# A change to a kernel

A Trainium2 kernel in Tile. Each change is traced through the code before it is run; then its result is given, and at the end why.

## The inputs

From the reference program:

~~~python
D_MODEL = 1024
BATCH = 1
SEQ = 4096
DEPTH = 1
CHUNK = 64
D_MIX = D_MODEL
SB_WIDTH = D_MIX // 2
SB_HEADS = 8
SB_HEAD_DIM = SB_WIDTH // SB_HEADS
SB_BLOCK = 128
HG_WIDTH = D_MIX - SB_WIDTH
HG_EXPAND = 128
HG_HEADS = HG_WIDTH // HG_EXPAND
PLE_DIM = 256
N_GROUPS = 4
EXPERTS_PER_GROUP = 8
N_EXPERTS = N_GROUPS * EXPERTS_PER_GROUP
TOP_K = 2
D_EXPERT = D_MODEL // 2
EPS = 1e-6
IN_COLS = 3 * SB_WIDTH + 4 * HG_WIDTH
kernel_name = "hymba_sb_hgrn2_hmoe_ple"
_drawn_inputs = setup_inputs
def setup_inputs(seed: int = 0) -> dict:
    key = jax.random.key(seed)
    ks = jax.random.split(key, 20)
    f32 = jnp.float32
    def nrm(k, shape, scale):
        return jax.random.normal(k, shape, f32) * scale
    def gain(k, shape):
        return 1.0 + 0.01 * jax.random.normal(k, shape, f32)
    return {
        "x": nrm(ks[0], (BATCH, SEQ, D_MODEL), 1.0),
        "p": nrm(ks[1], (DEPTH, BATCH, SEQ, PLE_DIM), 1.0),
        "attn_norm_w": gain(ks[2], (DEPTH, D_MODEL)),
        "w_in": nrm(ks[3], (DEPTH, D_MODEL, IN_COLS), D_MODEL ** -0.5),
        "sb_norm_w": gain(ks[4], (DEPTH, SB_WIDTH)),
        "hg_lower_bounds": nrm(ks[5], (DEPTH + 1, HG_WIDTH), 0.5),
        "hg_norm_w": gain(ks[6], (DEPTH, HG_WIDTH)),
        "w_out": nrm(ks[7], (DEPTH, D_MIX, D_MODEL), D_MIX ** -0.5),
        "ffn_norm_w": gain(ks[8], (DEPTH, D_MODEL)),
        "w_group_router": nrm(ks[9], (DEPTH, D_MODEL, N_GROUPS), D_MODEL ** -0.5),
        "b_group_router": nrm(ks[10], (DEPTH, N_GROUPS), 0.01),
        "w_expert_router": nrm(ks[11], (DEPTH, D_MODEL, N_EXPERTS), D_MODEL ** -0.5),
        "b_expert_router": nrm(ks[12], (DEPTH, N_EXPERTS), 0.01),
        "w_exp_gate": nrm(ks[13], (DEPTH, N_EXPERTS, D_MODEL, D_EXPERT), D_MODEL ** -0.5),
        "w_exp_up": nrm(ks[14], (DEPTH, N_EXPERTS, D_MODEL, D_EXPERT), D_MODEL ** -0.5),
        "w_exp_down": nrm(ks[15], (DEPTH, N_EXPERTS, D_EXPERT, D_MODEL), D_EXPERT ** -0.5),
        "ple_norm_w": gain(ks[16], (DEPTH, D_MODEL)),
        "w_ple_proj": nrm(ks[17], (DEPTH, PLE_DIM, D_MODEL), PLE_DIM ** -0.5),
        "w_ple_gate": nrm(ks[18], (DEPTH, D_MODEL, D_MODEL), D_MODEL ** -0.5),
        "final_norm_w": gain(ks[19], (D_MODEL,)),
    }
def setup_inputs(seed=0):
    import zlib
    import numpy as np
    out = dict(_drawn_inputs(seed))
    spreads = {}
    factors = {'attn_norm_w': 3.569,
     'sb_norm_w': 14.101,
     'hg_norm_w': 6.247,
     'ffn_norm_w': 3.826,
     'b_group_router': 5.013,
     'b_expert_router': 13.23,
     'ple_norm_w': 64.0,
     'final_norm_w': 32.209}
    for name, (base, spread) in spreads.items():
        noise = np.random.default_rng([zlib.crc32(name.encode()), seed]).standard_normal(out[name].shape)
        drawn = base * np.exp(spread * noise) if base else spread * noise
        out[name] = __import__('jax').numpy.asarray(drawn.astype(out[name].dtype))
    for name, factor in factors.items():
        out[name] = (out[name] * factor).astype(out[name].dtype)
    return out
~~~

## The kernel

This version passes the check below. Parts that the changes do not touch are left out, as marked.

~~~python
from contextlib import ExitStack
import concourse.bass as bass
import concourse.tile as tile
from concourse import mybir
from concourse.masks import make_identity
F32 = mybir.dt.float32
F32R = mybir.dt.float32r
BF = mybir.dt.bfloat16
I32 = mybir.dt.int32
U8 = mybir.dt.uint8
AF = mybir.ActivationFunctionType
OP = mybir.AluOpType
# ... lines 13 to 18 left out
P = 128
# ... lines 20 to 26 left out
    def tile(self, *a, **k):
        return self.next().tile(*a, **k)
# ... lines 29 to 31 left out
def weave(main, *sides):
    ev = [((i + 0.5) / len(main), 0, i, f) for i, f in enumerate(main)]
    for j, side in enumerate(sides):
        if isinstance(side, list):
            ev += [(at, j + 1, i, f) for i, (at, f) in enumerate(side)]
            continue
        st, lo, hi = side
        ev += [(lo + (hi - lo) * (i + 0.5) / len(st), j + 1, i, f) for i, f in enumerate(st)]
# ... lines 40 to 55 left out
CH = 256
NCH = T // CH
BPC = CH // P
LEV = [1, 2, 4, 8, 16, 32, 64]
NH, HD = 8, 64
# ... lines 61 to 75 left out
class Weights:
# ... lines 77 to 79 left out
    def steps(self, key, cols, scale, raws=None):
# ... lines 81 to 100 left out
        if raws:
            for k0, raw in zip(ks, raws):
# ... lines 103 to 105 left out
def mix_phase(tc, nc, x, anw, w_in, lbd, mix, qd, kd, vd, atd, C, flag, wp, atp, next_weights, filler):
    with tc.tile_pool(name="gw", bufs=1) as gw, tc.tile_pool(name="r4", bufs=3) as r4p, \
            tc.tile_pool(name="l6", bufs=2) as l6, tc.tile_pool(name="l4", bufs=2) as l4, \
            tc.tile_pool(name="v2", bufs=6) as v2, tc.tile_pool(name="tm", bufs=2) as tm, \
            tc.tile_pool(name="sm", bufs=1) as sm, \
            tc.tile_pool(name="pj", bufs=2, space=PSUM) as pj, tc.tile_pool(name="ptp", bufs=2, space=PSUM) as ptp, \
            tc.tile_pool(name="pz", bufs=2, space=PSUM) as pz, tc.tile_pool(name="po", bufs=2, space=PSUM) as po:
# ... lines 113 to 115 left out
        X, AT = {}, {}
# ... lines 117 to 122 left out
        def prep(c):
            st = {}
            def stat():
                ms = sm.tile([P, BPC], F32, name="xms", tag="xms")
                at = halves(atp)
                junk = at[1].rearrange("p k t -> p (k t)")
# ... lines 129 to 135 left out
                AT[c] = at
            def tr(g):
# ... lines 138 to 142 left out
                tag = "on" if c else ("on", "a", "sn", "sp")[g]
                f = tm.tile([P, 2, CH], F32, name=tag, tag=tag, bufs=3 if tag == "a" else None)
# ... lines 145 to 152 left out
        def atload(c):
            st = {}
            def get(g):
                st[g] = tm.tile([P, 2, CH], F32, name="a", tag="a", bufs=3)
# ... lines 157 to 169 left out
        for hp in range(2):
            for n, c0 in (("qf", 1536), ("ig", 2560)):
                cols[n + str(hp)] = [wv[:, :, c0 + 512 * j + 256 * hp:c0 + 512 * j + 256 * hp + 256] for j in range(2)]
# ... lines 173 to 189 left out
        before = gw.tile([P, 2, P], BF, name="amask")
# ... lines 191 to 202 left out
        def level_mask(B, j=None):
            n = 64 // B
            mf = tm.tile([P, 512], F32, name="on", tag="on")[:, 0:64]
# ... lines 206 to 236 left out
        def tok_major(at, wkey, b, part):
# ... lines 238 to 241 left out
            group(ps[0], (lambda k: at[0][:, k, s], lambda k: at[1][:, k, s]),
                  (lambda k: h[:, k, :], lambda k: l[:, k, :]), 2 * part, 2 * part + 2)
            return ps[0]
        def col_major(at, wkey, j, part):
# ... lines 246 to 250 left out
            group(o, (lambda k: h[:, k, s], lambda k: l[:, k, s]),
                  (lambda k: at[0][:, k, :], lambda k: at[1][:, k, :]), 4 * part, 4 * part + 4)
            return o
        def proj_a(c):
            at = AT[c]
            def vv(b, part):
                o = tok_major(at, "v", b, part)
# ... lines 258 to 269 left out
            def qk(key, pr, part):
                if key == "k" and pr == 0 and part == 0:
                    begin()
                o = col_major(at, key, pr, part)
# ... lines 274 to 281 left out
                cs = slice(c * CH, (c + 1) * CH)
                nc.sync.dma_start(kd.rearrange("(r p) t -> p r t", p=P)[:, :, cs], kT[c][:, :, P:])
                nc.sync.dma_start(qd.rearrange("(r p) t -> p r t", p=P)[:, :, cs], qT[c])
            return st + [fin]
        def attn(c):
            S = {}
            def zz(h):
                pr = h // 2
                for j in range(2):
                    S["z", h + j] = pz.tile([P, 2, 256], F32, name="z", tag="z")
                for b in range(BPC):
                    for j in range(2):
                        lo = j * HD
                        nc.tensor.matmul(S["z", h + j][:, b, :], qT[c][lo:lo + HD, pr, b * P:(b + 1) * P],
                                         kT[c][lo:lo + HD, pr, b * P:b * P + 256], start=True, stop=True)
            def sig(h):
                zf = S["z", h].rearrange("p a b -> p (a b)")
                sn = tm.tile([P, 512], F32, name="sn", tag="sn")
                sp = tm.tile([P, 512], F32, name="sp", tag="sp")
                nc.scalar.activation(sn, zf, AF.Sigmoid, scale=-0.125)
                nc.scalar.activation(sp, zf, AF.Sigmoid, scale=0.125)
                pt = pms[h % 2]
                nc.vector.tensor_tensor_scan(pt[:, 511::-1], sn[:, ::-1], rst.rearrange("p a b -> p (a b)")[:, ::-1], 1.0,
                                             op0=OP.mult, op1=OP.max)
                a = tm.tile([P, 512], F32, name="a", tag="a", bufs=3)
                nc.gpsimd.tensor_tensor(a, sp, pt[:, 1:513], op=OP.mult)
                nc.vector.tensor_copy(pcar[:, c, h, :], pt[:, 0:512].rearrange("p (a b) -> p a b", a=BPC)[:, :, 0])
                S[h] = a
            def tt(h):
                pt = ptp.tile([P, 4, P], F32, name="aT", tag="tp")
                for j in range(4):
                    nc.tensor.transpose(pt[:, j, :], S[h][:, j * P:(j + 1) * P], C["id"])
                t = tm.tile([P, 4, P], F32, name="aTs", tag="aTs", bufs=1)
                nc.vector.tensor_tensor(t.rearrange("p (b w) t -> p b w t", w=2), pt.rearrange("p (b w) t -> p b w t", w=2),
                                        before.rearrange("p (o w) t -> p o w t", o=1).broadcast_to([P, 2, 2, P]), op=OP.mult)
                S[h, "t"] = t
            def avm(h):
                if h == 0:
                    for b in range(BPC):
                        S["o", b] = po.tile([P, 512], F32, name="o", tag="o")
                for b in range(BPC):
                    o = S["o", b][:, h * HD:(h + 1) * HD]
                    i = c * BPC + b
                    nc.tensor.matmul(o, S[h, "t"][:, 2 * b, :], vt[i - 1][:, h * HD:(h + 1) * HD], start=True, stop=False)
                    nc.tensor.matmul(o, S[h, "t"][:, 2 * b + 1, :], vt[i][:, h * HD:(h + 1) * HD], start=False, stop=True)
            def ostat():
                ms = sm.tile([P, BPC, NH], F32, name="oms", tag="oms")
                for b in range(BPC):
                    sq = tm.tile([P, 512], F32, name="on", tag="on")
                    nc.scalar.activation(sq, S["o", b], AF.Square)
                    nc.vector.tensor_reduce(ms[:, b, :], sq.rearrange("p (h d) -> p h d", h=NH), axis=AX.X, op=OP.add)
                S["ms"] = ms
            def onorm():
                S["r"] = sm.tile([P, BPC * NH], F32, name="ors", tag="ors")
                rsqrt_newton(nc, sm, S["r"], S["ms"].rearrange("p b h -> p (b h)"), 1.0 / HD, EPS, "onr")
            def oput(b):
                i = c * BPC + b
                on = tm.tile([P, NH, HD], F32, name="on", tag="on")
                nc.vector.tensor_tensor(on, S["o", b].rearrange("p (h d) -> p h d", h=NH),
                                        S["r"][:, b * NH:(b + 1) * NH].rearrange("p (h o) -> p h o", o=1).broadcast_to([P, NH, HD]),
                                        op=OP.mult)
                nc.sync.dma_start(mix[i * P:(i + 1) * P, 0:512], on.rearrange("p h d -> p (h d)"))
            def stage(h):
                if h < NH:
                    if h % 2 == 0:
                        zz(h)
                    sig(h)
                if 2 <= h <= NH + 1:
                    tt(h - 2)
                if h >= 3:
                    avm(h - 3)
            n = NH + 3
            st = [(0.85 * (h + 0.5) / n, lambda h=h: stage(h)) for h in range(n)]
            return st + [(0.87, ostat), (0.9, onorm)] + [(0.94 + 0.03 * b, lambda b=b: oput(b)) for b in range(BPC)]
        Q = {}
        def proj_b(hp, c):
            at = AT[c]
            key = (hp, c)
            Q[key] = {}
            def ig(b, part):
# ... lines 362 to 371 stand in the diff
                u = l4.tile([P, 2, 2, CH], F32, name="kq", tag="l4")
                Q[key].update(f=t[:, 0], q=t[:, 1], S=t[:, 2].rearrange("p h (c t) -> p (h c) t", t=P), kh=u[:, 0], qg=u[:, 1])
            def qf(j, h, part):
                if j == 1 and h == 0 and part == 0:
                    begin()
                o = col_major(at, f"qf{hp}", 2 * j + h, part)
                if part == 1:
                    q = Q[key]
                    hh = 2 * hp + h
                    sg = tm.tile([P, 512], F32, name="sp", tag="sp")[:, 0:CH]
                    nc.scalar.activation(sg, o, AF.Sigmoid)
                    if j == 1:
                        f = q["f"][:, h, :]
                        nc.gpsimd.tensor_scalar(f, sg, oml[:, hh:hh + 1], lb[:, hh:hh + 1], op0=OP.mult, op1=OP.add)
                        nc.gpsimd.tensor_scalar(q["kh"][:, h, :], f, -1.0, 1.0, op0=OP.mult, op1=OP.add)
                    else:
                        nc.vector.tensor_tensor(q["q"][:, h, :], o, sg, op=OP.mult)
                        nc.gpsimd.tensor_tensor(q["qg"][:, h, :], q["q"][:, h, :], q["f"][:, h, :], op=OP.mult)
            st = [lambda j=j, h=h, part=part: qf(j, h, part) for j in (1, 0) for h in range(2) for part in range(2)]
            return st + [lambda b=b, part=part: ig(b, part) for b in range(BPC) for part in range(4)]
        def rec(hp, c):
            key = (hp, c)
            q = Q[key]
            S = {}
            G = 2 * BPC
            def gs(t):
                return t.rearrange("p h (c t) -> p (h c) t", t=P)
            def parts(li):
                t = tm.tile([P, 512], F32, name="aTs", tag="aTs", bufs=1)
                n = 512
                if li < 0:
                    nc.vector.tensor_tensor(t, q["kh"].rearrange("p h t -> p (h t)"), q["q"].rearrange("p h t -> p (h t)"), op=OP.mult)
                elif li == 0:
                    n = 256
                    k, v = (w.rearrange("p h (n two) -> p (h n) two", two=2) for w in (q["kh"], q["qg"]))
                    nc.vector.tensor_tensor(t[:, 0:n], k[:, :, 0], v[:, :, 1], op=OP.mult)
                else:
                    k, v = (w.rearrange("p h (n two b) -> p (h n) two b", two=2, b=2) for w in (q["kh"], q["qg"]))
# ... lines 410 to 416 stand in the diff
            def narrow(li):
                h, l = S["p", li]
                n = h.shape[1]
                d = pz.tile([P, 512], F32, name="dg", tag="z")[:, 0:n]
                nc.tensor.matmul(d, C["onesr"], h, start=True, stop=False)
                nc.tensor.matmul(d, C["onesr"], l, start=False, stop=True)
                if li < 0:
                    nc.vector.tensor_tensor(q["S"], d.rearrange("p (g t) -> p g t", t=P),
                                            C["id"].rearrange("p (o t) -> p o t", o=1).broadcast_to([P, G, P]), op=OP.mult)
                    return
                B = LEV[li]
                sv = q["S"].rearrange("p g (n two b) -> p (g n) two b", two=2, b=B)[:, :, 1, :]
                for j in range(li + 1):
                    nc.vector.copy_predicated(sv, masks[li + j].rearrange("p g (n b) -> p (g n) b", b=B),
                                              d[:, j * 256:(j + 1) * 256].rearrange("p (n b) -> p n b", b=B))
            def grow(li):
                B = LEV[li]
                N2 = 2 * CH // (2 * B)
                tv = q["f"].rearrange("p h (n two b) -> p (h n) two b", two=2, b=B)[:, :, :, 0]
                qf = q["qg"].rearrange("p h (n two b) -> p (h n) two b", two=2, b=B)
                kf = q["kh"].rearrange("p h (n two b) -> p (h n) two b", two=2, b=B)
                nc.vector.tensor_tensor(qf[:, :, 1, :], qf[:, :, 1, :], tv[:, :, 0:1].broadcast_to([P, N2, B]), op=OP.mult)
                nc.gpsimd.tensor_tensor(kf[:, :, 0, :], kf[:, :, 0, :], tv[:, :, 1:2].broadcast_to([P, N2, B]), op=OP.mult)
                if li < 6:
                    nc.vector.tensor_tensor(tv[:, :, 0], tv[:, :, 0], tv[:, :, 1], op=OP.mult)
                else:
                    S["T"] = sm.tile([P, N2], F32, name="hT", tag="hT")
                    nc.vector.tensor_tensor(S["T"], tv[:, :, 0], tv[:, :, 1], op=OP.mult)
            def lev(li):
                B = LEV[li]
                n = 64 // B
                d = pz.tile([P, 2 * G, n, B], F32, name="lev", tag="z")[:, 0:G]
                qv = q["qg"].rearrange("p h (c n two b) -> p (h c) n two b", two=2, b=B, n=n)
                M = P if li < 6 else 64
                for g in range(G):
                    nc.tensor.matmul(d[0:M, g, :, :], gs(q["kh"])[:, g, 0:M], qv[:, g, :, 1, :], start=True, stop=True)
                grow(li)
                sv = q["S"].rearrange("p g (n two b) -> p (g n) two b", two=2, b=B)
                if li == 6:
                    nc.vector.tensor_copy(sv[0:M, :, 1, :], d[0:M].rearrange("p g n b -> p (g n) b"))
                    return
                nc.vector.copy_predicated(sv[:, :, 1, :], masks[li + 1].rearrange("p g (n b) -> p (g n) b", b=B),
                                          d.rearrange("p g n b -> p (g n) b"))
            def khT():
                pt = ptp.tile([P, G, P], F32, name="khT", tag="tp")
                for g in range(G):
                    nc.tensor.transpose(pt[:, g, :], gs(q["kh"])[:, g, :], C["id"])
                S["kt"] = tm.tile([P, G, P], F32, name="a", tag="a", bufs=3)
                nc.scalar.activation(S["kt"], pt, AF.Copy)
            def out(j):
                if j == 0:
                    S["o"] = po.tile([P, BPC, 2, P], F32, name="o", tag="o")
                o = S["o"]
                u = pz.tile([P, 4, P], F32, name="u", tag="z")
                for h in range(2):
                    v = Q[key, "v", j][:, h * P:(h + 1) * P]
                    g = h * BPC + j
                    nc.tensor.matmul(o[:, j, h, :], q["S"][:, g, :], v, start=True, stop=False)
                    nc.tensor.matmul(u[:, h, :], S["kt"][:, g, :], v, start=True, stop=True)
                    nc.tensor.matmul(o[:, j, h, :], gs(q["qg"])[:, g, :], state[:, 2 * hp + h, :], start=False, stop=True)
                for h in range(2):
                    g = h * BPC + j
                    nc.vector.scalar_tensor_tensor(state[:, 2 * hp + h, :], state[:, 2 * hp + h, :], S["T"][:, g:g + 1],
                                                   u[:, h, :], op0=OP.mult, op1=OP.add)
            def norm1():
                sq = tm.tile([P, 512], F32, name="on", tag="on")
                nc.scalar.activation(sq, S["o"].rearrange("p a b c -> p (a b c)"), AF.Square)
                ms = sm.tile([P, 4], F32, name="hms", tag="hms")
                nc.vector.tensor_reduce(ms, sq.rearrange("p (a d) -> p a d", a=4), axis=AX.X, op=OP.add)
                S["r"] = sm.tile([P, 4], F32, name="hrs", tag="hrs")
                rsqrt_newton(nc, sm, S["r"], ms, 1.0 / P, EPS, "hnr")
            def norm2():
                on = tm.tile([P, BPC, 2, P], F32, name="on", tag="on")
                nc.vector.tensor_tensor(on.rearrange("p a b c -> p (a b) c"), S["o"].rearrange("p a b c -> p (a b) c"),
                                        S["r"].rearrange("p (h o) -> p h o", o=1).broadcast_to([P, 4, P]), op=OP.mult)
                for j in range(BPC):
                    onf = on[:, j].rearrange("p b c -> p (b c)")
                    nc.gpsimd.tensor_tensor(onf, onf, Q[key, "v", j][:, 256:512], op=OP.mult)
# ... lines 495 to 503 stand in the diff
            pmx = sm.tile([P, 1], F32, name="pmx")
            nc.vector.tensor_reduce(pmx, pcar.rearrange("p a b c -> p (a b c)"), axis=AX.X, op=OP.max)
            pt = ptp.tile([P, P], F32, name="pmt", tag="tp")
            nc.tensor.transpose(pt[0:1, :], pmx, C["id"])
            nc.vector.tensor_reduce(pmx[0:1, :], pt[0:1, :], axis=AX.X, op=OP.max)
            nc.vector.tensor_scalar(flag, pmx[0:1, :], 0.0, None, op0=OP.is_gt)
        jobs = [("A", 0, c) for c in range(NCH)] + [("B", hp, c) for hp in range(2) for c in range(NCH)]
        def spread(st, lo, hi):
            return [(lo + (hi - lo) * (i + 0.5) / len(st), f) for i, f in enumerate(st)]
        last = NCH - 1
        late, behind = [], []
        for i, (kind, hp, c) in enumerate(jobs):
            sides = [behind]
            main = proj_a(c) if kind == "A" else proj_b(hp, c)
            if kind == "A":
                behind = attn(c)
            else:
                now, behind = rec(hp, c)
                sides.append(now)
            if not i:
                sides.append(spread(W.steps("q", cols["q"], nw), 0.02, 0.35))
            if i + 1 < len(jobs):
                nk, _, n_c = jobs[i + 1]
                if nk == "A":
                    sides.append(prep(n_c))
                    if n_c + 1 < NCH:
                        sides.append([(0.99, lambda n_c=n_c: xload(n_c + 1))])
                else:
                    sides.append(atload(n_c))
            if (kind, c) == ("A", last):
                sides.append(spread(W.steps("qf0", cols["qf0"], nw), 0.36, 0.62))
                sides.append(spread(W.steps("ig0", cols["ig0"], nw), 0.7, 0.99))
            if (kind, c) == ("A", 3):
                sides.append([(0.1 + 0.1 * i, lambda m=m: level_mask(*m)) for i, m in enumerate([(1,), (2, 0), (2, 1), (4,), (8,), (16,), (32,)])] + [(0.9, lower_bounds)])
            if (kind, hp, c) == ("B", 0, 1):
                sides.append([(0.9, final_flag)])
            if (kind, hp, c) == ("B", 0, 8):
                sides.append(spread(W.steps("qf1", cols["qf1"], nw), 0.1, 0.9))
            if (kind, hp, c) == ("B", 0, last):
                sides.append(spread(W.steps("ig1", cols["ig1"], nw), 0.55, 0.99))
            if (kind, hp, c) == ("B", 1, 8):
                sides.append(spread(next_weights(W, 0), 0.1, 0.9))
            if (kind, hp, c) == ("B", 1, last):
                sides.append(spread(next_weights(W, 1), 0.5, 0.85))
            if (kind, hp, c) == ("B", 1, last):
                em, chunks = filler
                em.inside(halves(atp))
                em.new["pt"] = lambda: ptp.tile([P, 2, 256], F32, name="ftp", tag="tp")
                em.new["pe"] = lambda: pj.tile([P, 512], F32, name="fpe", tag="pj")
                turn = iter(["sn", "sp"] * T)
                em.new["o"] = lambda: (lambda n: tm.tile([P, 512], F32, name=n, tag=n))(next(turn))
                first, fs = em.steps(chunks)
                sides.append([(0.3, first), (0.88, lambda: late.extend(em.weights(
                    lambda: r4p.tile([P, D], F32, name="raw", tag="r4"))))])
            weave(main, *sides)
        pre = halves(atp)[0].rearrange("p k t -> p (k t)").bitcast(F32)
        pre = [pre[:, b * D:(b + 1) * D] for b in range(BPC)]
        for b in range(BPC):
            nc.sync.dma_start(pre[b], mix[b * P:(b + 1) * P, :])
        mT = wp.tile([P, KC, 512], F32R, name="W", tag="W")
        ew = wp.tile([P, KC, 512], F32R, name="W", tag="W").rearrange("p (a k j) n -> p a k (j n)", a=2, k=2)
        for f in late:
            f(ew)
        weave(fs, [(0.8 * i / len(behind), f) for i, (_, f) in enumerate(behind)])
        return W, mT, pre
def phase_a_general(tc, nc, mix, qd, kd, vd, C, R, first):
    flag = nc.values_load(R["aflag"][0:1, 0:1], min_val=0, max_val=1)
    with tc.If(flag > 0):
        with tc.For_i(0, T // P, 1) as iv, tc.tile_pool(name="gw", bufs=1) as gw, tc.tile_pool(name="gs", bufs=2) as gs, \
                tc.tile_pool(name="gp", bufs=2, space=PSUM) as gp:
            msk = gw.tile([P, P], BF, name="gmask")
            nc.gpsimd.memset(msk, 0.0)
            nc.gpsimd.affine_select(msk, msk, pattern=[[-1, P]], compare_op=OP.is_gt, fill=-1e30, base=0, channel_multiplier=1)
            zr = gw.tile([P, P], F32, name="gzero")
            nc.vector.memset(zr, 0.0)
            car = gw.tile([P, NH], F32, name="gcar")
            nc.vector.memset(car, 1.0)
            acc = gw.tile([P, NH * HD], F32, name="gacc")
            nc.vector.memset(acc, 0.0)
            q = gw.tile([HD, NH, P], F32, name="gq")
            nc.sync.dma_start(q, qd.rearrange("(h d) t -> d h t", d=HD)[:, :, bass.ds(iv * P, P)])
            def block(r0, diag):
# ... lines 586 to 590 left out
                for h in range(NH):
# ... lines 592 to 595 left out
                    sn = gs.tile([P, P], F32, name="gsn" + n, tag="gsn" + n)
                    sp = gs.tile([P, P], F32, name="gsp" + n, tag="gsp" + n)
                    nc.scalar.activation(sn, z, AF.Sigmoid, scale=-0.125)
                    nc.scalar.activation(sp, z, AF.Sigmoid, scale=0.125)
                    pt = gs.tile([P, P + 1], F32, name="gpt" + n, tag="gpt" + n)
                    nc.vector.tensor_copy(pt[:, P:P + 1], car[:, h:h + 1])
                    nc.vector.tensor_tensor_scan(pt[:, P - 1::-1], sn[:, ::-1], zr, car[:, h:h + 1], op0=OP.mult, op1=OP.add)
                    nc.vector.tensor_tensor(sp, sp, pt[:, 1:P + 1], op=OP.mult)
                    nc.vector.tensor_copy(car[:, h:h + 1], pt[:, 0:1])
                    aT = gp.tile([P, P], F32, name="gaT" + n, tag="gaT")
                    nc.tensor.transpose(aT, sp, C["id"])
                    nc.scalar.activation(sn, aT, AF.Copy)
                    o = gp.tile([P, HD], F32, name="go" + n, tag="go")
                    nc.tensor.matmul(o, sn, v[:, h * HD:(h + 1) * HD], start=True, stop=True)
# ... lines 610 to 623 left out
        for b, t in enumerate(first):
# ... lines 625 to 646 left out
def phase_c(tc, nc, x, mix, fnw, wgr, bgr, wer, ber, h1d, mnd, idtab, C, R, W, mT, first, wp, atp, filler):
    with tc.tile_pool(name="cw", bufs=1) as cw, tc.tile_pool(name="cst", bufs=2) as cst, \
            tc.tile_pool(name="cx", bufs=4, reuse_waits="tile") as cx, \
            tc.tile_pool(name="ch", bufs=3) as chp, tc.tile_pool(name="cs", bufs=2) as cs, \
            tc.tile_pool(name="pj", bufs=3, space=PSUM) as pj, tc.tile_pool(name="ptp", bufs=3, space=PSUM) as ptp, \
            tc.tile_pool(name="pr", bufs=2, space=PSUM) as pr:
# ... lines 653 to 731 left out
        def post(c):
# ... lines 733 to 777 left out
            def small(name, *shape):
                return cs.tile([P] + list(shape), F32, name=name, tag=name)
# ... lines 780 to 883 left out
            if c == CN - 2:
                at = [0.02, 0.38, 0.44, 0.5, 0.56, 0.62, 0.66, 0.72, 0.74, 0.75, 0.76, 0.77, 0.97, 0.975]
                return [(a, f) for a, (_, f) in zip(at, st + late)], []
# ... lines 887 to 905 left out
        st, last = post(CN - 1)
        (_, stat), t0, t1, t2, t3, (_, l0), (_, l1), (_, back) = st
        r1, r2, r3, r4, rm, r5 = (f for _, f in last)
        plan = [(0, stat)] + [(6 + g, t[1]) for g, t in enumerate((t0, t1, t2, t3))]
        plan += [(10, l0), (11, l1), (12, back), (12, r1), (12, r2), (12, r3), (12, r4), (part - 1, rm), (part - 1, r5)]
        weave(fs[1:1 + part], [(at * 0.4, f) for at, f in late], [((n + 0.01) / part, f) for n, f in plan])
# ... lines 912 to 914 left out
class Embed:
# ... lines 916 to 930 left out
    def inside(self, pair):
        at = {}
        def ring(n, parts):
            def f():
                at[n] = at.get(n, -1) + 1
                return parts[at[n] % len(parts)]
# ... lines 937 to 941 left out
    def steps(self, chunks, ready=None):
# ... lines 943 to 970 left out
        chunks = list(chunks)
        for c, r in zip(chunks, ready or []):
# ... lines 973 to 977 left out
        st = []
        for i, c in enumerate(chunks):
# ... lines 980 to 989 left out
MAXCAP = max(CAPS)
# ... lines 991 to 996 left out
class Pieces:
    def __init__(self, nc, seq, load, rp, sp, ahead, shape, special):
        self.special = special
        self.nc, self.seq, self.load, self.rp, self.sp = nc, seq, load, rp, sp
# ... lines 1001 to 1011 left out
    def split_a(self):
        if self.ns < len(self.seq):
# ... lines 1014 to 1018 left out
            h = self.sp.tile([P] + self.shape, F32R, name="wph", tag="wph")
            l = self.sp.tile([P] + self.shape, F32R, name="wpl", tag="wpl")
# ... lines 1021 to 1077 left out
        V.tensor_scalar(d, d, float(P), float(NROW), op0=OP.mult, op1=OP.add)
# ... lines 1079 to 1104 left out
def token_rows(nc, pool, R, q):
# ... lines 1106 to 1114 left out
    for j, m in enumerate(("ebase", "ecap", "edelta")):
# ... lines 1116 to 1122 left out
def phase_d(tc, nc, wg, wu, wd, fnw, wpp, p, wpg, pnw, mnd, idtab, yd, C, R, em, fs, early, last_chunks, drp, dsp, dx):
    with tc.tile_pool(name="dw", bufs=1) as dw, tc.tile_pool(name="dt", bufs=2) as dt, \
            tc.tile_pool(name="pd", bufs=2, space=PSUM, reuse_waits="tile") as pd, \
            tc.tile_pool(name="ptp", bufs=2, space=PSUM, reuse_waits="tile") as ptp, ExitStack() as es:
# ... lines 1127 to 1163 left out
        def load(key, t):
# ... lines 1165 to 1181 left out
            if kind == "g":
                v = t.rearrange("p (k two c) -> p k two c", two=2, c=P)
                for j, w in enumerate((wg, wu)):
# ... lines 1185 to 1193 left out
        def embed_b(t, key, a, b):
            for k, o in enumerate((a, b)):
# ... lines 1196 to 1210 left out
        def gather(e):
            X[e] = []
            for s, b in enumerate(blocks(e)):
# ... lines 1214 to 1218 left out
        def xtr(e, k, pool=ptp):
# ... lines 1220 to 1223 left out
            for s, b in enumerate(blocks(e)):
# ... lines 1225 to 1230 left out
        def gu(e, f, part):
# ... lines 1232 to 1246 left out
            if part == 3:
                g, u = S[0][:, 0:n], S[1][:, 0:n]
                sg = dh.tile([P, MAXCAP], F32, name="dsg", tag="dsg")[:, 0:n]
                ht = dh.tile([P, MAXCAP], F32, name="dht", tag="dht")[:, 0:n]
                nc.scalar.activation(sg, g, AF.Sigmoid)
                nc.vector.tensor_tensor(ht, sg, g, op=OP.mult)
# ... lines 1253 to 1274 left out
        with tc.tile_pool(name="fl", bufs=1) as fl:
# ... lines 1276 to 1278 left out
            lead += list(zip((2.2, 2.4, 8.5, 8.6, 8.7, len(fs) - 2), tables)) + [(8, indices), (8, lambda: gather(0)), (8.3, W.split_a), (8.3, W.split_b)]
# ... lines 1280 to 1284 left out
        dh = es.enter_context(tc.tile_pool(name="dh", bufs=2))
# ... lines 1286 to 1312 left out
def phase_d_over(tc, nc, wg, wu, wd, fnw, mnd, idtab, yd, C, R):
    nov = nc.values_load(R["ovt"][0:1, 2 * MAXOV:2 * MAXOV + 1], min_val=0, max_val=MAXOV)
    with tc.If(nov > 0):
        with tc.For_i(0, nov, 1) as iv, tc.tile_pool(name="ow", bufs=1) as ow, tc.tile_pool(name="os", bufs=2) as osp, \
                tc.tile_pool(name="op", bufs=1, space=PSUM) as op:
# ... lines 1318 to 1332 left out
            for f in range(FB):
# ... lines 1334 to 1341 left out
                sg = osp.tile([P, P], F32, name="osg", tag="osg")
                nc.scalar.activation(sg, pss[0], AF.Sigmoid)
                nc.vector.tensor_tensor(sg, sg, pss[0], op=OP.mult)
                nc.vector.tensor_tensor(ht[:, f, :], sg, pss[1], op=OP.mult)
# ... lines 1346 to 1354 left out
def phase_e(tc, nc, h1d, yd, ed, fnlw, out, C, R, W, drp, dx, filler):
    NB_ = T // P
    with tc.tile_pool(name="ew", bufs=1) as ew, tc.tile_pool(name="et", bufs=3) as et, \
            tc.tile_pool(name="es", bufs=2) as es, tc.tile_pool(name="ehp", bufs=6) as ehp, \
            tc.tile_pool(name="eyp", bufs=6) as eyp, \
            tc.tile_pool(name="pj", bufs=5, space=PSUM) as pj, \
            tc.tile_pool(name="ptp", bufs=3, space=PSUM) as ptp:
# ... lines 1362 to 1410 left out
        def proj(i):
            ps = {}
            def pp(n, part):
# ... lines 1414 to 1421 left out
                if part == 3:
                    g = es.tile([P, 512], F32, name="eg", tag="eg", bufs=4)
                    nc.scalar.activation(g, ps["g"], AF.Sigmoid)
# ... lines 1425 to 1441 left out
        side += [(0.45 + 0.06 * k, f) for k, f in enumerate(p0)] + [(0.94, lambda: tr(0, 0)), (0.97, lambda: tr(0, 1))]
# ... lines 1443 to 1478 left out
def trunk(tc, x, p, attn_norm_w, w_in, sb_norm_w, hg_lower_bounds, hg_norm_w, w_out, ffn_norm_w, w_group_router,
# ... lines 1480 to 1482 left out
    with tc.tile_pool(name="dram", bufs=1, space=DRAM) as dp, tc.tile_pool(name="c", bufs=1) as cp, tc.manual_schedule():
# ... lines 1484 to 1508 left out
        with ExitStack() as early_e, ExitStack() as early:
# ... lines 1510 to 1512 left out
            with tc.tile_pool(name="AT", **right) as at1, tc.tile_pool(name="W", bufs=5, side="right") as w5:
# ... lines 1514 to 1552 left out
~~~

## The check

Each version is built for the chip and then run in the instruction-level simulator with its race detector on. The run must end, and the outputs must be finite and agree with the reference within bounds. A version can fail by a data race, a semaphore race, a deadlock, NaN or inf, wrong values, a read of memory that it has not written, or a refusal by the build. The simulator fills memory that was never written with NaN and refuses most reads of bytes that still belong to an earlier tile. Tile gives a tile its slot at its first write; tiles of one tag take their slots in the order in which the code first writes them, while other ready work may be reordered; a deadlock over slots is found when the kernel is built.

## Change 1, to the kernel above

~~~diff
--- before.py
+++ after.py
@@ -362,10 +362,9 @@
                 o = tok_major(at, f"ig{hp}", b, part)
                 if part == 3:
                     t = v2.tile([P, 512], F32, name="hvg", tag="v")
-                    sg = tm.tile([P, 512], F32, name="sn", tag="sn")
                     nc.scalar.activation(t[:, 0:256], o[:, 0:256], AF.Copy)
-                    nc.scalar.activation(sg[:, 0:256], o[:, 256:512], AF.Sigmoid)
-                    nc.vector.tensor_tensor(t[:, 256:512], o[:, 256:512], sg[:, 0:256], op=OP.mult)
+                    nc.scalar.activation(t[:, 256:512], o[:, 256:512], AF.Sigmoid)
+                    nc.vector.tensor_tensor(t[:, 256:512], o[:, 256:512], t[:, 256:512], op=OP.mult)
                     Q[key, "v", b] = t
             def begin():
                 t = l6.tile([P, 3, 2, CH], F32, name="fqs", tag="l6")
@@ -410,7 +409,7 @@
                     for j in range(2):
                         nc.vector.tensor_tensor(t.rearrange("p (j n b) -> p j n b", j=2, b=2)[:, j], v[:, :, 1, :],
                                                 k[:, :, 0, j:j + 1].broadcast_to([P, 128, 2]), op=OP.mult)
-                h, l = (tm.tile([P, 512], F32R, name=m, tag=m) for m in ("on", "sp"))
+                h, l = (tm.tile([P, 512], F32R, name=m, tag=m) for m in ("sn", "sp"))
                 nc.scalar.activation(h[:, 0:n], t[:, 0:n], AF.Copy)
                 nc.vector.tensor_tensor(l[:, 0:n], t[:, 0:n], h[:, 0:n].bitcast(F32), op=OP.subtract)
                 S["p", li] = h[:, 0:n], l[:, 0:n]
@@ -495,9 +494,9 @@
                     r0 = c * CH + j * P
                     nc.sync.dma_start(mix[r0:r0 + P, 512 + hp * 256:512 + (hp + 1) * 256], onf)
             st = [lambda li=li: lev(li) for li in range(2, 7)] + [khT] + [lambda j=j: out(j) for j in range(BPC)] + [norm1, norm2]
-            at = [(0.55, lambda: parts(-1)), (0.57, lambda: parts(0)), (0.59, lambda: grow(0)), (0.66, lambda: narrow(-1)),
-                  (0.665, lambda: parts(1)), (0.72, lambda: narrow(0)), (0.725, lambda: grow(1)), (0.78, lambda: narrow(1))]
-            at += [(0.84 + 0.067 * i, f) for i, f in enumerate(st)]
+            at = [(0.52, lambda: parts(-1)), (0.56, lambda: parts(0)), (0.565, lambda: grow(0)), (0.69, lambda: narrow(-1)),
+                  (0.695, lambda: parts(1)), (0.75, lambda: narrow(0)), (0.755, lambda: grow(1)), (0.87, lambda: narrow(1))]
+            at += list(zip((0.94, 1.0, 1.065, 1.13, 1.2, 1.29, 1.33, 1.38, 1.42, 1.5), st))
             return [v for v in at if v[0] < 1], [(p - 1, f) for p, f in at if p >= 1]
         def final_flag():
             nc.vector.memset(pcar[:, 0, :, 0], 0.0)
~~~

### Trace

1. The diff, hunk by hunk.
 - `ig`: the `sn` scratch is removed. The sigmoid goes into `t[:, 256:512]` (tag `v`), and the multiply runs in place there.
 - `parts`: the `h` tile moves from tag `on` to tag `sn`. `l` stays in `sp`. Both tags belong to `tm`, `bufs=2`.
 - `rec`: new positions for `parts`, `grow` and `narrow`. The ten later steps are zipped with explicit positions, five levels, `khT`, two `out`, `norm1`, `norm2`.

2. Hunk 1. Does the in-place multiply read the bytes it should? ScalarE writes `t[:, 256:512]`, then VectorE reads it with PSUM `o` and writes the same 256 columns element for element. It has one PSUM input and one SBUF input, fp32, 1x mode. Tile tracks the dependence between the two engines on `t`. Both halves are written before `Q[key, "v", b] = t`. The reader in `norm2` takes `[:, 256:512]`, as before. Nothing is wrong there.

3. Hunk 3, order inside one `rec`. `proj_b` has 8 `qf` and 8 `ig` steps, at (i+0.5)/16. The last `qf` is at 7.5/16 = 0.469 and `parts(-1)` at 0.52, so `q`, `kh` and `qg` are complete. `parts(0)` at 0.56 reads before `grow(0)` at 0.565. `parts(1)` at 0.695 reads before `grow(1)` at 0.755. `narrow(-1)` at 0.69 writes all of `q["S"]` before `narrow(0)` at 0.75, `narrow(1)` at 0.87 and `lev(2)` at 0.94. The zip has ten positions for ten steps. `lev(3)` at 1.0 becomes 0.0 in the next job. The values stay right by order.

4. Hunk 2, steady B job. `sn` tiles: `parts(-1)`, `parts(0)`, then `parts(1)` at 0.695. The third takes the slot read last by `narrow(-1)` at 0.69. `sp` follows the same pattern, and `qf` takes its last `sp` at 0.469. With `ig` no longer using `sn`, no other printed step of a steady B job asks for it. That job closes.

5. Which other code shares a job with `parts`? `sides = [behind]` uses the previous job's tail. In job `("B", 0, 0)` that tail is `attn(15)`, with stages at 0.85*(h+0.5)/11:
 - stage 6 at 0.502, stage 7 at 0.5795, stage 8 at 0.657, stage 9 at 0.734.
 
 Merged order, by position:
 - 0.502: `sig(6)`, `tt(4)`, `avm(3)`
 - 0.52: `parts(-1)`
 - 0.531: `ig` step
 - 0.56: `parts(0)`; 0.565: `grow(0)`
 - 0.5795: `sig(7)`, `tt(5)`, `avm(4)`
 - 0.594 and 0.656: `ig` steps
 - 0.657: `tt(6)`, `avm(5)`
 - 0.69: `narrow(-1)`.

6. Slots of `sn` in that stretch. `sig(5)` and `sig(6)` hold the two slots, and each is free once its scan has read it. `parts(-1)` takes one for `h`, `parts(0)` takes the other. `sig(7)` is the third request: `nc.scalar.activation(sn, zf, AF.Sigmoid, scale=-0.125)` is its first write. The `h` of `parts(-1)` is last read by `nc.tensor.matmul(d, C["onesr"], h, ...)` in `narrow(-1)` at 0.69, and the `h` of `parts(0)` by `narrow(0)` at 0.75. So the sigmoid of `sig(7)` waits for `narrow(-1)` on TensorE.

7. Can TensorE reach `narrow(-1)` while `sig(7)` waits? Before it in TensorE's order stand `tt(5)`, `avm(4)`, `ig` matmuls, `tt(6)`, `avm(5)`.
 - `tt(5)`'s transposes read `S[5]`, ready; `avm(4)` reads the `aTs` tile made at stage 6, ready.
 - `tt(6)`'s transposes read `S[6]`, ready, and take the `tp` slot that `tt(4)`'s multiply released.
 - `avm(5)` reads `S[5, "t"]`, which the VectorE multiply in `tt(5)` writes.
 
 That multiply is coded after the scan of `sig(7)`, `nc.vector.tensor_tensor_scan(pt[:, 511::-1], sn[:, ::-1], ...)`. The Trainium skill's TensorE page calls the ScalarE and VectorE queues strict FIFO, and says matmuls stay in program order. The scan reads the blocked `sn`, so the multiply of `tt(5)` cannot run.

8. The ring is then: sigmoid(7) waits for the slot, released by `narrow(-1)`; `narrow(-1)` stands behind `avm(5)`; `avm(5)` waits for the multiply of `tt(5)`; that multiply stands behind scan(7); scan(7) waits for sigmoid(7).

9. Does the same ring exist in the version that passes, where `l` already used `sp`? There `parts(-1)` is at 0.55, `parts(0)` at 0.57, `sig(7)` at 0.5795 and `narrow(-1)` at 0.66, just after stage 8. The third `sp` request also waits for `narrow(-1)`. But the scan reads only `sn`, and `sp` is read by `nc.gpsimd.tensor_tensor(a, sp, ...)`. VectorE passes scan(7), the carry copy and `tt(5)`, so `avm(5)` and `narrow(-1)` run and `sp` is freed. Its `h` was in `on`, which `attn` asks for only from 0.87. The new tag is what puts VectorE into the ring.

10. Could reordering dissolve it? The kernel is traced under `tc.manual_schedule()`, and the positions are chosen by hand, so the coded order per engine is the likely one. `narrow(-1)` would have to be lifted above `avm(5)`, or `tt(5)`'s multiply above the scan. The body of `weave` is partly left out; its printed lines sort by these positions.

11. The single `aTs` slot: `parts(-1)` must wait for `avm(4)` at stage 7. TensorE reaches `avm(4)` through ready work (step 7), so this wait ends. Filler tiles on `sn` and `sp`: the body of `em.steps` is left out, and nothing is concluded from it.

12. Weighing: hunk 1 and the value order of hunk 3 hold. The certain fault in coded order is the `sn` ring in job `("B", 0, 0)`, a cycle over slots, expected to be found when the kernel is built. Forecast: deadlock.

Verdict before the run: it deadlocks (chance of passing: 9 in 100).

### Result

The version deadlocked.

~~~text
DeadlockException: Deadlock detected!
Tile sn_9198 (needed by I-9200, InstActivation from kernel.py::301) is waiting for a slot of tag 'sn' (without tag= or offset=, a tile's tag is its name) of pool 'tm' (bufs=2); all of that tag's slots are held by sn_9178, sn_9191.
If the tiles on a line above must be live at the same time, raise bufs= for their tag or give some of them another tag.
  line 1548, in kernel: with tile.TileContext(nc) as tc:
~~~

## Trying a fix

Steps 6 to 8 already found the ring. I-9200 at line 301 is the `sn` sigmoid of `sig(7)`, its tile is sn_9198; the holders sn_9178 and sn_9191 are `h` of `parts(-1)` and `parts(0)` in job `("B", 0, 0)`. Only that job mixes `sig` with `parts`, so only its `h` needs another tag.

~~~diff
--- before.py
+++ after.py
@@ -410,5 +410,5 @@
                         nc.vector.tensor_tensor(t.rearrange("p (j n b) -> p j n b", j=2, b=2)[:, j], v[:, :, 1, :],
                                                 k[:, :, 0, j:j + 1].broadcast_to([P, 128, 2]), op=OP.mult)
-                h, l = (tm.tile([P, 512], F32R, name=m, tag=m) for m in ("sn", "sp"))
+                h, l = (tm.tile([P, 512], F32R, name=m, tag=m) for m in ("sn" if hp or c else "on", "sp"))
                 nc.scalar.activation(h[:, 0:n], t[:, 0:n], AF.Copy)
                 nc.vector.tensor_tensor(l[:, 0:n], t[:, 0:n], h[:, 0:n].bitcast(F32), op=OP.subtract)
~~~

In job `("B", 0, 0)` only `sig` now asks for `sn`, so scan(7) and the multiply of `tt(5)` run, `narrow(-1)` follows and frees `sp`. `ostat` at 0.87 meets one live `on` tile, the `h` of `parts(1)`, which `narrow(1)` can free. No tag or buffer is added. The risk is the new order around stage 9, now before `narrow(0)`, and left-out steps of `atload` and the filler; both look unlikely to close a ring. Chance of passing: 82 in 100.

The patched version passed the check.

The run confirms that moving `h` off `sn` in job `("B", 0, 0)` removes the ring and that the rest of that order builds; the patched version was not run on a chip. The patch cures the fault and adds no ordering beyond the slot waits on `on` in that job. It gives up the tag move for `h` in that one job. The printed lines show no other job that needs it. The in-place `ig` and the new positions were not tested alone.

## Why change 1 failed

The rule that decides the case is that a third tile of a tag with `bufs=2` waits while two are held, and that a wait which closes a ring over the engines' orders is found at build. The message gives the first half and the check's description the second. The order is read from the printed positions, under `tc.manual_schedule()`; the lines of `weave` that apply them are left out. Before the change `h` sat in `on`, so no scan waited for `narrow`.

On a chip. The build stops while the instructions are being ordered, so no program exists and nothing reaches a chip.

The trace in hindsight. Steps 5 to 8 decided it, naming the blocked sigmoid, both holders and every link of the ring. One remark in step 10 goes too far: the printed lines of `weave` only build the list of positions, and no printed line sorts it.

The result settles step 10's doubt: no reordering dissolved the ring. Step 9 names rightly what protected the earlier kernel, and the patched version bears it out: with `h` back in `on` for that job alone, the blocked `sp` closes no ring even at the new positions. Step 11 left `em.steps` open; that did not change the finding.

To carry over. When a tile moves to another tag, list every requester of that tag in each woven job, the transition job included. For each request made while all of the tag's slots are held, check whether the instruction that frees a slot stands behind work that needs the blocked one, directly or through another engine's queue.
